# A change to a kernel

A Trainium2 kernel in raw Bass. Each change is traced through the code before it is run; then its result is given, and at the end why.

## The inputs

From the reference program:

~~~python
D_MODEL = 1024
BATCH = 1
SEQ = 256
DEPTH = 2
GRID_W = 64
HEAD_DIM = 64
ROPE_THETA = 10000.0
PLE_DIM = 256
NORM_EPS = 1e-6
NEG_INF = -1e30
Q_BLOCK = 128
A_HEADS = 4
A_Q_RANK = 256
A_KV_RANK = 128
A_NOPE = 64
A_ROPE = 32
A_V = 64
B_HEADS = 4
B_KV_HEADS = 2
C_PATTERNS = ((128, 1), (512, 4), (2048, 16))
C_HEADS_PER_GROUP = 4
C_BLOCK = 64
D_HEADS = 4
D_KV_HEADS = 2
D_HALF_WINDOW = 128
D_BLOCK = 128
N_BRANCHES = 4
BRANCH_WIDTH = 256
A_COLS = A_Q_RANK + A_KV_RANK + A_ROPE
B_COLS = (B_HEADS + 2 * B_KV_HEADS) * HEAD_DIM
C_COLS = len(C_PATTERNS) * 3 * C_HEADS_PER_GROUP * HEAD_DIM
D_COLS = (D_HEADS + 2 * D_KV_HEADS) * HEAD_DIM
GATE_COLS = N_BRANCHES * D_MODEL
IN_COLS = A_COLS + B_COLS + C_COLS + D_COLS + GATE_COLS
SPLIT_POINTS = (A_COLS, A_COLS + B_COLS, A_COLS + B_COLS + C_COLS, A_COLS + B_COLS + C_COLS + D_COLS)
D_FF = 4096
N_EXPERTS = 8
TOP_K = 2
MOE_FF = 3584
MOE_BLOCK = 128
N_DENSE = (DEPTH + 1) // 2
N_MOE = DEPTH // 2
def setup_inputs(seed: int = 0) -> dict:
    key = jax.random.key(seed)
    ks = iter(jax.random.split(key, 32))
    f32 = jnp.float32
    def w(shape, fan_in):
        return jax.random.normal(next(ks), shape, f32) * (fan_in ** -0.5)
    def gain(shape):
        return 1.0 + 0.05 * jax.random.normal(next(ks), shape, f32)
    return {
        "x": jax.random.normal(next(ks), (BATCH, SEQ, D_MODEL), f32),
        "p": jax.random.normal(next(ks), (DEPTH, BATCH, SEQ, PLE_DIM), f32),
        "w_in": w((DEPTH, D_MODEL, IN_COLS), D_MODEL),
        "a_qa_g": gain((DEPTH, A_Q_RANK)),
        "a_kva_g": gain((DEPTH, A_KV_RANK)),
        "a_w_uq": w((DEPTH, A_Q_RANK, A_HEADS * (A_NOPE + A_ROPE)), A_Q_RANK),
        "a_w_ukv": w((DEPTH, A_KV_RANK, A_HEADS * (A_NOPE + A_V)), A_KV_RANK),
        "b_q_g": gain((DEPTH, HEAD_DIM)),
        "b_k_g": gain((DEPTH, HEAD_DIM)),
        "d_sink": 0.5 * jax.random.normal(next(ks), (DEPTH, D_HEADS), f32),
        "w_branch": w((DEPTH, N_BRANCHES, BRANCH_WIDTH, D_MODEL), BRANCH_WIDTH),
        "w_out": w((DEPTH, D_MODEL, D_MODEL), D_MODEL),
        "mix_pre_g": gain((DEPTH, D_MODEL)),
        "mix_post_g": gain((DEPTH, D_MODEL)),
        "ffn_pre_g": gain((DEPTH, D_MODEL)),
        "ffn_post_g": gain((DEPTH, D_MODEL)),
        "ffn_w_gate": w((N_DENSE, D_MODEL, D_FF), D_MODEL),
        "ffn_w_up": w((N_DENSE, D_MODEL, D_FF), D_MODEL),
        "ffn_w_down": w((N_DENSE, D_FF, D_MODEL), D_FF),
        "router_w": w((N_MOE, D_MODEL, N_EXPERTS), D_MODEL),
        "router_b": 0.01 * jax.random.normal(next(ks), (N_MOE, N_EXPERTS), f32),
        "moe_w_gate": w((N_MOE, N_EXPERTS, D_MODEL, MOE_FF), D_MODEL),
        "moe_w_up": w((N_MOE, N_EXPERTS, D_MODEL, MOE_FF), D_MODEL),
        "moe_w_down": w((N_MOE, N_EXPERTS, MOE_FF, D_MODEL), MOE_FF),
        "ple_w_proj": w((DEPTH, PLE_DIM, D_MODEL), PLE_DIM),
        "ple_w_gate": w((DEPTH, D_MODEL, D_MODEL), D_MODEL),
        "ple_post_g": gain((DEPTH, D_MODEL)),
    }
def setup_inputs(seed=0):
    import zlib
    import numpy as np
    out = dict(_drawn_inputs(seed))
    spreads = {}
    factors = {'d_sink': 3.395, 'router_b': 8.0}
    for name, (base, spread) in spreads.items():
        noise = np.random.default_rng([zlib.crc32(name.encode()), seed]).standard_normal(out[name].shape)
        drawn = base * np.exp(spread * noise) if base else spread * noise
        out[name] = __import__('jax').numpy.asarray(drawn.astype(out[name].dtype))
    for name, factor in factors.items():
        out[name] = (out[name] * factor).astype(out[name].dtype)
    return out
~~~

## The kernel

This version passes the check below. Parts that the changes do not touch are left out, as marked.

~~~python
from contextlib import ExitStack
import numpy as np
import concourse.bass as bass
from concourse import mybir
ALU = mybir.AluOpType
ACT = mybir.ActivationFunctionType
AX = mybir.AxisListType
F32 = mybir.dt.float32
F32R = mybir.dt.float32r
I32 = mybir.dt.int32
P = 128
D_MODEL, SEQ, DEPTH = 1024, 256, 2
NT = SEQ // P
NK = D_MODEL // P
HD = 64
GRID_W, ROPE_THETA = 64, 10000.0
EPS, MASKED = 1e-6, -1e30
A_Q_RANK, A_KV_RANK, A_ROPE, A_NOPE, A_HEADS = 256, 128, 32, 64, 4
# ... lines 19 to 26 left out
D_FF, MOE_FF, N_EXPERTS = 4096, 3584, 8
CAP = P
PLE_DIM = 256
RING = 6
SLOT = 2048
WORK = 26176
CW = SLOT // NK
# ... lines 34 to 41 left out
def constants():
# ... lines 43 to 64 left out
    pos = np.arange(NT)[None, :] * P + p[:, None]
# ... lines 66 to 104 left out
MIXER = mixer_steps()
ROPES = [s[1] for s in MIXER if s[0] == "rope"]
NSETS = {"A": 1, "B": 1, "C": 3, "D": 1}
JOBS = [(s[2], s[3]) for s in MIXER if s[0] == "score"]
# ... lines 109 to 115 stand in the diff
    for layer in range(DEPTH):
        order += [(layer, kind, t) for kind in ("low_q", "low_kv") for t in range(NT)]
        order += [(layer, kind, t) for t in range(NT) for kind in ("post", "fpre")]
        order += [(layer, "fpost", t) for t in range(NT)]
# ... lines 120 to 122 left out
STAT = statistics()
def exchange_uses():
    uses = []
    def add(layer, *name):
        uses.append((layer,) + name)
    for layer in range(DEPTH):
        for t in range(NT):
            for b in range(2):
                add(layer, "pre", t, b)
        for s in MIXER:
            if s[0] == "z":
                add(layer, "z", s[1][0])
# ... lines 135 to 173 left out
class FeedForward:
    def __init__(self, sem):
# ... lines 176 to 179 left out
        self.down_done = sem("ff_down_done")
class ExpertPass:
    def __init__(self, sem, tag, slots, loads0):
# ... lines 183 to 189 left out
        self.down_done = sem(f"{tag}_down_done")
# ... lines 191 to 209 left out
    for layer in range(DEPTH):
# ... lines 211 to 235 left out
WHERE = {v: k for k, v in PLAN.items()}
FF_BODIES = D_FF // (2 * CW)
FF_BLOCKS = 2 * CW // P
N_FFN_BLOCKS = D_FF // P
# ... lines 240 to 242 left out
def trunk(nc, args):
# ... lines 244 to 248 left out
    with ctx:
# ... lines 250 to 260 left out
        ring = sb("ring", [P, RING, SLOT])
        ring_lo = nc.alloc_sbuf_tensor_at("ring_lo", [P, RING, SLOT], F32R, offset=ring_at)
# ... lines 263 to 266 left out
        work = sb("work", [P, WORK])
# ... lines 268 to 270 left out
        gain = sb("gain", [P, 2, D_MODEL])
# ... lines 272 to 280 left out
        rstd = sb("rstd", [P, len(STAT)])
# ... lines 282 to 292 left out
        def carve(start=0):
            at = [start]
            def take(n):
                at[0] += n
                assert at[0] <= WORK
                return work[:, at[0] - n:at[0]]
# ... lines 299 to 312 left out
        kz = take(14 * SEQ).rearrange("p (b s) -> p b s", b=14)
        staged = take(2 * NT * 384).rearrange("p (n t c) -> p n t c", n=2, t=NT)
        rot = take(2 * 384).rearrange("p (n c) -> p n c", n=2)
        qa_sb = xn[:, :, 0:384]
        mergedT = xn[:, :, :].rearrange("p t (b s) -> p (t b) s", s=SEQ)
# ... lines 318 to 324 stand in the diff
        hidden_lo = rounded("hidden_lo", 17408, [P, 4, SEQ])
        take = carve(18432)
        hidden = take(2 * SEQ)
        silu = take(4 * SEQ)
# ... lines 329 to 337 left out
        y_hi = rounded("y_hi", 23040, [P, D_MODEL])
        y_lo = rounded("y_lo", 24064, [P, D_MODEL])
# ... lines 340 to 358 left out
        ps = ctx.enter_context(nc.psum_tensor("ps", [P, 8, 512], F32))
        O_BANK = ps[:, 3, 0:SEQ]
        def acc(t):
            return ps[:, 4 + 2 * t:6 + 2 * t, :]
# ... lines 363 to 375 left out
        slot_in = [sem(f"slot{i}_loaded") for i in range(RING)]
        gain_in = [sem(f"gain{i}_loaded") for i in range(2)]
# ... lines 378 to 380 left out
        sq_done, rstd_done = sem("sumsq_done"), sem("rstd_done")
        sqb_done, rstdb_done = sem("sumsq_b_done"), sem("rstd_b_done")
        xn_done, x_done = sem("normed_ready"), sem("residual_ready")
# ... lines 384 to 388 left out
        unit_ready, egate_done, unit_done = sem("unit_ready"), sem("gate_exp_ready"), sem("unit_merged")
        mix_done = sem("mix_ready")
        ple_done, ple_gate, ple_prod = sem("ple_ready"), sem("ple_gate_ready"), sem("ple_product_ready")
        route_exp_in, route_exp, routed = sem("route_difference_ready"), sem("route_exp_ready"), sem("routed")
        overflow_ready, moe_done = sem("overflow_known"), sem("moe_done")
        dve_step, act_step, pool_step = sem("vector_step"), sem("scalar_step"), sem("pool_step")
# ... lines 395 to 397 left out
        weight_hi, weight_split = sem("weight_hi_ready"), sem("weight_split")
        ffn = FeedForward(sem)
        main_pass = ExpertPass(sem, "moe", slot_in, [(LOOPS[1] + j) // RING for j in range(RING)])
        over_pass = ExpertPass(sem, "over", [sem(f"over_slot{i}_loaded") for i in range(RING)], [0] * RING)
        over_ranked = sem("over_ranks_ready")
        def ring_slot(j):
            return (LOOPS[0] + j) % RING
        def expert_slot(j):
            return (LOOPS[1] + j) % RING
        def tile_number(layer, kind, t, b):
# ... lines 408 to 416 stand in the diff
        def loaded(eng, pos):
            eng.wait_ge(slot_in[pos % RING], 16 * (pos // RING + 1))
        def released(pos):
            what = PLAN[pos]
# ... lines 421 to 423 left out
            if kind == "gate":
                order = BRANCH_ORDER.index("ABCD"[what[2]])
                return unit_ready, UNITS * layer + 8 * order + 2 * what[3] + 2
            if kind == "branch":
                return unit_ready, UNITS * layer + 8 * BRANCH_ORDER.index("ABCD"[what[2]]) + 8
            if kind == "out":
                return mix_done, NT * (layer + 1)
# ... lines 431 to 435 left out
        def _(sp):
            w_in_v = [w_in[l].rearrange("(k p) c -> p k c", p=P) for l in range(DEPTH)]
            def load(pos):
                layer, kind, *r = PLAN[pos]
                dst, wide = slot_of(pos), None
                if kind == "z":
                    c, w = r
                    dst = dst.rearrange("p (k c) -> p k c", k=NK)[:, :, 0:w]
                    src = w_in_v[layer][:, :, c:c + w]
                elif kind == "gate":
                    c = GATE0 + r[0] * D_MODEL + r[1] * CW
                    dst = dst.rearrange("p (k c) -> p k c", k=NK)
                    src = w_in_v[layer][:, :, c:c + CW]
                else:
                    dst = dst.rearrange("p (k c) -> p k c", k=2)
                    if kind == "branch":
                        src = w_branch[layer, r[0]].rearrange("(k p) c -> p k c", p=P)
                    elif kind == "out":
                        src = w_out[layer].rearrange("(i k p) c -> i p k c", p=P, k=2)[r[0]]
                    elif kind == "proj":
                        src = ple_w_proj[layer].rearrange("(k p) c -> p k c", p=P)
                    else:
                        src = ple_w_gate[layer].rearrange("(i k p) c -> i p k c", p=P, k=2)[r[0]]
# ... lines 459 to 464 left out
                sp.dma_start(dst, src).then_inc(slot_in[pos % RING], 16)
            def loop_ended(run):
                if run is ffn:
                    sp.wait_ge(ffn.gu_ready, N_FFN_BLOCKS)
                    sp.wait_ge(ffn.down_split, 2 * FF_BODIES)
# ... lines 470 to 472 left out
            def ffn_loads(body):
                for i in range(2):
                    for j in range(3):
                        n = 3 * i + j
                        if isinstance(body, int):
                            sp.wait_ge(*released(LOOPS[0] - RING + n))
                        elif j < 2:
                            sp.wait_ge(ffn.gu_ready, (body - 1) * FF_BLOCKS + 2 * (i + 1))
                        else:
                            sp.wait_ge(ffn.down_split, (body - 1) * 2 + i + 1)
                        dst = ring[:, ring_slot(n), :].rearrange("p (k c) -> p k c", k=NK if j < 2 else 2)
                        sp.dma_start(dst, ffn_views[j][2 * body + i]).then_inc(slot_in[ring_slot(n)], 16)
            def expert_load(run, j, b, e, c):
                if isinstance(b, int) and b == 0:
                    if run is main_pass:
                        sp.wait_ge(*released(LOOPS[1] - RING + j))
# ... lines 489 to 493 left out
                src = expert_views[j // 2][e][c][j % 2]
                sp.dma_start(dst, src).then_inc(run.slots[expert_slot(j)], 16)
# ... lines 496 to 542 left out
            for t in range(NT):
                sp.wait_ge(x_done, X_COUNT(DEPTH - 1, 2, t))
# ... lines 545 to 547 left out
        def _(pool):
            step = Count(pool_step)
            gains = [g for l in range(DEPTH) for g in (mix_pre_g[l], mix_post_g[l], ffn_pre_g[l], ffn_post_g[l], ple_post_g[l])]
            def load_gain(n):
                if n >= len(gains):
                    return
                if n >= 2:
# ... lines 555 to 557 left out
                    else:
                        pool.wait_ge(x_done, X_COUNT(last_layer, {1: 0, 3: 1, 4: 2}[last], NT - 1))
                pool.dma_start(gain[:, n % 2, :], gains[n].partition_broadcast(P)).then_inc(gain_in[n % 2], 16)
# ... lines 561 to 574 left out
            def stat(layer, kind, t, width=D_MODEL):
                n = STAT[(layer, kind, t)]
                pool.wait_ge(sq_done, n + 1)
                step.up(nc.gpsimd.tensor_scalar(var[:, n:n + 1], sumsq[:, n:n + 1], 1.0 / width, EPS, ALU.mult, ALU.add))
                step.wait(pool)
                nc.gpsimd.tensor_tensor(rstd[:, n:n + 1], var[:, n:n + 1], minus_half[:, 0:1], ALU.pow).then_inc(rstd_done, 1)
# ... lines 581 to 588 left out
            for layer in range(DEPTH):
# ... lines 590 to 592 left out
                else:
                    pool.wait_ge(x_done, X_COUNT(layer - 1, 2, NT - 1))
# ... lines 595 to 615 left out
                pool.wait_ge(mix_done, NT * (layer + 1))
                pool.wait_ge(x_done, X_COUNT(layer, 0, NT - 1))
# ... lines 618 to 627 left out
        def _(pe):
# ... lines 629 to 636 left out
            def turn_tile(layer, kind, src, t):
                for b in range(2):
                    bank = bank_for(layer, kind, t, b)
                    for i in range(4):
                        c = (4 * b + i) * P
                        m = nc.tensor.transpose(bank[:, i * P:(i + 1) * P], src[:, t, c:c + P], ident)
                    m.then_inc(ex_ready, 1)
            def turn_split_tile(layer, kind, src, t):
                for b in range(2):
                    for i in range(4):
                        c = (4 * b + i) * P
                        m = nc.tensor.transpose(acc(t)[:, b, i * P:(i + 1) * P], src[:, t, c:c + P], ident)
                    m.then_inc(tile_turned, 1)
# ... lines 650 to 656 stand in the diff
                            m = mm(acc(t)[:, half, :], a[:, 2 * i + k, t * P:(t + 1) * P], w[:, k, half * 512:(half + 1) * 512],
                                   start=(i == k == n == 0), stop=(i == 3 and k == 1 and n == 2))
                return m
            def swap(layer, item):
# ... lines 661 to 695 left out
            def feed_forward(body, more=None):
                block0 = body * FF_BLOCKS
                def gate_up(j):
                    wait_from(pe, ffn.hidden_ready, block0 + j - 3)
                    if j % 2 == 0:
                        pe.wait_ge(ffn.up_gate_split, body * 4 + j + 2)
                    cols = slice((j % 2) * P, (j % 2 + 1) * P)
                    for i in range(2):
                        hi = up_gate_hi_w[:, 2 * (j // 2) + i, :].rearrange("p (k c) -> p k c", k=NK)
                        lo = ring_lo[:, ring_slot(3 * (j // 2) + i), :].rearrange("p (k c) -> p k c", k=NK)
# ... lines 706 to 709 left out
                    m.then_inc(ffn.gu_ready, 1)
                def down(j, first=False, last=False):
                    pe.wait_ge(ffn.hidden_ready, block0 + j + 1)
                    if j in (0, 2):
                        pe.wait_ge(ffn.down_split, 2 * body + j // 2 + 1)
                    jj = j % 4
                    down_product(acc, range(NT), jj, first, last).then_inc(ffn.down_done, 1)
# ... lines 717 to 728 left out
            def down_product(to, tiles, j, first, last):
                hi, lo = [w[:, j // 2, :].rearrange("p (k c) -> p k c", k=2) for w in (down_hi_w, down_lo_w)]
# ... lines 731 to 750 left out
            def expert_down(run, b, first=False, last=False):
                pe.wait_ge(run.turned_split, b + 1)
                for j in range(E_BLOCKS):
# ... lines 754 to 756 left out
                    if j % 2:
                        m.then_inc(run.down_done, 1)
# ... lines 759 to 767 left out
            def expert_chunk(run):
                def chunk(b, e, c):
                    no_chunk_before = isinstance(b, int) and b == 0
                    no_expert_before = isinstance(e, int)
                    def product(bank, j):
# ... lines 773 to 776 left out
                        hi = up_gate_hi_w[:, j, :].rearrange("p (k c) -> p k c", k=4)
                        lo = ring_lo[:, expert_slot(j), :].rearrange("p (k c) -> p k c", k=4)
# ... lines 779 to 822 left out
            for layer in range(DEPTH):
# ... lines 824 to 827 left out
                for s in MIXER:
                    if s[0] == "z":
                        c, w = s[1]
                        pos = WHERE[(layer, "z", c, w)]
# ... lines 832 to 886 left out
                    elif s[0] == "fill":
# ... lines 888 to 890 left out
                        wait_from(pe, unit_done, UNITS * layer + u - 1)
                        bank = ps[:, 6 + u % 2, :]
                        pos = WHERE[(layer, "gate", n, c // 2)]
                        loaded(pe, pos)
                        wg = slot_of(pos).rearrange("p (k c) -> p k c", k=NK)
# ... lines 896 to 898 left out
                        pos = WHERE[(layer, "branch", n)]
                        loaded(pe, pos)
                        pe.wait_ge(o_done, len(JOBS) // 2 * layer + 2 * (order + 1))
                        wb = slot_of(pos).rearrange("p (k c) -> p k c", k=2)
                        for k in range(2):
# ... lines 904 to 911 stand in the diff
                    m.then_inc(mix_done, 1)
                for t in range(NT):
                    pe.wait_ge(xn_done, 2 * NT * layer + NT + t + 1)
                    if layer % 2 == 0:
                        pe.wait_ge(x_done, X_COUNT(layer, 0, t))
                        turn_split_tile(layer, "fpre", xn, t)
                    else:
                        turn_tile(layer, "fpre", xn, t)
                if layer % 2 == 0:
                    pe.wait_ge(tile_split, tile_number(layer, "fpre", NT - 1, 1) + 1)
# ... lines 922 to 925 left out
                else:
                    emptied(layer, "fpre", NT - 1, 1)
# ... lines 928 to 953 left out
                pos = WHERE[(layer, "proj")]
# ... lines 955 to 963 left out
                for t in range(NT):
                    for i in range(4):
                        if t == 0 and i % 2 == 0:
                            turned = i // 2
                            pe.wait_ge(x_done, X_COUNT(layer, 1, turned))
# ... lines 969 to 974 left out
        def _(act):
            copy, activation = nc.scalar.copy, nc.scalar.activation
# ... lines 977 to 980 left out
            def square(which, src, rubbish):
                n = STAT[which]
                wait_from(act, sq_done, n)
                activation(rubbish, src, ACT.Square, accum_out=sumsq[:, n:n + 1]).then_inc(sq_done, 1)
            def turned_tile(layer, kind, t):
                for b in range(2):
                    bank = taken(layer, kind, t, b).rearrange("p (i s) -> p i s", i=4)
                    copy(hT[:, 4 * b:4 * b + 4, t * P:(t + 1) * P], bank).then_inc(ex_done, 1)
            def tile_his(layer, kind, t):
                for b in range(2):
                    act.wait_ge(tile_turned, tile_number(layer, kind, t, b) + 1)
                    copy(hT_hi[:, 4 * b:4 * b + 4, t * P:(t + 1) * P], acc(t)[:, b, :].rearrange("p (i s) -> p i s", i=4))\
                        .then_inc(tile_hi, 1)
            def merged_his(layer, u):
                act.wait_ge(unit_done, UNITS * layer + u + 1)
                copy(hT_hi[:, u % 8, :], mergedT[:, u % 8, :]).then_inc(merged_hi, 1)
# ... lines 997 to 1003 stand in the diff
                        bank = taken(layer, "swap", item, u)
                        dst = qaT if item == "Aq" else kaT
                        copy(dst[0:A_QK, 2 * u:2 * u + 2, :], bank[0:A_QK, :].rearrange("p (h s) -> p h s", h=2)).then_inc(ex_done, 1)
                elif item == "An":
                    for u, (a, n) in enumerate(((0, 2), (2, 1))):
                        bank = taken(layer, "swap", item, u)
                        copy(lowT[:, a:a + n, :], bank[:, 0:n * SEQ].rearrange("p (h s) -> p h s", h=n)).then_inc(ex_done, 1)
                elif item[-1] == "q":
                    a = 0 if item[0] in "BD" else 2 + 2 * int(item[1])
                    bank = taken(layer, "swap", item, 0)
                    copy(qT[:, a:a + 2, :], bank.rearrange("p (h s) -> p h s", h=2)).then_inc(ex_done, 1)
                else:
                    bank = taken(layer, "swap", item, 0)
                    act.wait_ge(kz_zero, layer + 1)
                    for half in range(2):
                        r = slice(half * HD, (half + 1) * HD)
                        if item[0] in "BD":
                            ins = copy(kz[r, half, :], bank[r, 0:SEQ])
# ... lines 1022 to 1025 left out
            def up_gate_his(i, body):
                for n in range(2):
                    j = 3 * i + n
                    act.wait_ge(slot_in[ring_slot(j)], ((LOOPS[0] + j) // RING + 1 + body) * 16)
                    copy(up_gate_hi_w[:, 2 * i + n, :], ring[:, ring_slot(j), :]).then_inc(ffn.up_gate_hi, 1)
            def silus(body, last=False):
                block0 = body * FF_BLOCKS
                for j in range(FF_BLOCKS):
                    if j % 2 == 0:
                        n = 3 * (j // 2) + 2
                        act.wait_ge(slot_in[ring_slot(n)], ((LOOPS[0] + n) // RING + 1 + body) * 16)
                        wait_from(act, ffn.down_done, block0 + j - 2)
                        copy(down_hi_w[:, j // 2, :], ring[:, ring_slot(n), :]).then_inc(ffn.down_hi, 1)
                    act.wait_ge(ffn.gu_ready, block0 + j + 1)
                    wait_from(act, ffn.hidden_ready, block0 + j - 3)
                    activation(silu[:, j, :], ps[:, j, SEQ:2 * SEQ], ACT.Silu).then_inc(ffn.silu_ready, 1)
# ... lines 1042 to 1045 left out
            def expert_his(run, b, j):
                slot = expert_slot(j)
                act.wait_ge(run.slots[slot], (run.loads0[j] + 1 + b) * 16)
                if j < 4:
                    copy(up_gate_hi_w[:, j, :], ring[:, slot, :]).then_inc(run.up_gate_hi, 1)
                else:
                    wait_from(act, run.down_done, 2 * (b - 1) + j - 3)
                    copy(down_hi_w[:, j - 4, :], ring[:, slot, :]).then_inc(run.down_hi, 1)
# ... lines 1054 to 1057 left out
            def turned_his(run, b):
                act.wait_ge(run.turned, b + 1)
                copy(hidden_hi[:, :, 0:CAP], TURN_BANK.rearrange("p (j n) -> p j n", j=E_BLOCKS)).then_inc(run.turned_hi, 1)
            def tokens(run, b, e, half, first):
# ... lines 1062 to 1064 left out
                copy(tokens_hi[:, 4 * half:4 * half + 4, :], GATHER[half].rearrange("p (k n) -> p k n", k=4)).then_inc(run.tokens_hi, 1)
            def routing(run, e, first):
# ... lines 1067 to 1070 left out
                copy(cur_spread[:, :], SPREAD_BANK[:, 0:SEQ]).then_inc(run.spread_ready, 1)
            def y_his(run, e):
                act.wait_ge(run.down_done, 2 * (e + 1) * E_CHUNKS)
                activation(y_hi[:, :], acc(0).rearrange("p b c -> p (b c)"), ACT.Copy, scale=cur_g).then_inc(run.y_hi_done, 1)
            def expert_chunk(run):
                def chunk(b, e, c):
# ... lines 1077 to 1098 left out
                    copy(e_up, UP_BANK).then_inc(run.up_copied, 1)
# ... lines 1100 to 1109 left out
            for layer in range(DEPTH):
# ... lines 1111 to 1115 left out
                for s in MIXER:
                    if s[0] == "z":
                        c, w = s[1]
                        bank = taken(layer, "z", c)
                        copy(z[:, :, c:c + w], bank.rearrange("p (t s) -> p t s", t=NT)[:, :, 0:w]).then_inc(ex_done, 1)
# ... lines 1121 to 1127 left out
                    elif s[0] == "project_a":
                        for t in range(NT):
# ... lines 1130 to 1132 left out
                            copy(qa_sb[:, t, :], bank[:, 0:384]).then_inc(ex_done, 1)
                            bank = taken(layer, "kva", t)
                            copy(kva[:, t, :], bank).then_inc(ex_done, 1)
# ... lines 1136 to 1146 left out
                    elif s[0] == "turn":
                        _, j, b, h = s
                        for g in range(NSETS[b]):
# ... lines 1150 to 1152 left out
                            copy(pT[:, n % NPT, :, :], bank.rearrange("p (k s) -> p k s", k=NT)).then_inc(ex_done, 1)
                    elif s[0] == "pv" and s[3] % 2:
                        _, j, b, h = s
                        act.wait_ge(pv_done, SETS * layer + SET0[j + 1])
                        copy(oT[:, 2 * BRANCH_ID[b] + h // 2, :], O_BANK).then_inc(o_done, 1)
                    elif s[0] == "fill":
                        u = s[1]
                        act.wait_ge(unit_ready, UNITS * layer + u + 1)
                        wait_from(act, unit_done, UNITS * layer + u - 1)
                        activation(egate[:, u % 2, :], ps[:, 6 + u % 2, 0:SEQ], ACT.Exp, scale=-1.0).then_inc(egate_done, 1)
                        if u > UNITS - NK:
                            merged_his(layer, u - 1)
# ... lines 1165 to 1182 stand in the diff
                    silus(FF_BODIES - 1, last=True)
                    act.wait_ge(ffn.down_done, N_FFN_BLOCKS)
                    for t in range(NT):
                        square((layer, "fpost", t), acc(t).rearrange("p b c -> p (b c)"), junk)
                else:
                    bank = taken(layer, "logits")
                    copy(lg, bank[:, 0:NT * 8].rearrange("p (t e) -> p t e", t=NT)).then_inc(ex_done, 1)
# ... lines 1190 to 1192 left out
                    copy(rank, bank[:, 0:24].rearrange("p (t e) -> p t e", t=3)).then_inc(ex_done, 1)
# ... lines 1194 to 1200 left out
                    for t in range(NT):
                        square((layer, "fpost", t), fsum[:, t, :], junk)
                bank = taken(layer, "pt")
                copy(pleT, bank.rearrange("p (k s) -> p k s", k=2)).then_inc(ex_done, 1)
                weight_his(layer, "ple", 0)
                for t in range(NT):
                    for half in range(2):
                        bank = taken(layer, "proj", t, half)
                        copy(proj[:, t, half * 512:(half + 1) * 512], bank).then_inc(ex_done, 1)
# ... lines 1210 to 1215 left out
                for t in range(NT):
                    act.wait_ge(ple_done, NT * layer + t + 1)
                    activation(xn[:, t, :], acc(t).rearrange("p b c -> p (b c)"), ACT.Sigmoid).then_inc(ple_gate, 1)
                    act.wait_ge(ple_prod, NT * layer + t + 1)
                    square((layer, "ple", t), xn[:, t, :], junk)
                    if layer + 1 < DEPTH:
                        act.wait_ge(x_done, X_COUNT(layer, 2, t))
                        square((layer + 1, "pre", t), x[:, t, :], junk)
        @block.vector
        def _(dve):
            step = Count(dve_step)
            v = nc.vector
            def link(ins, s=None):
                s = s or step
                s.up(ins)
                s.wait(dve)
            def normed(layer, kind, g, t):
                n, k = 5 * layer + g, STAT[(layer, kind, t)]
                dve.wait_ge(gain_in[n % 2], 16 * (n // 2 + 1))
                dve.wait_ge(rstd_done, k + 1)
                v.scalar_tensor_tensor(out=xn[:, t, :], in0=x[:, t, :], scalar=rstd[:, k:k + 1], in1=gain[:, n % 2, :],
                                       op0=ALU.mult, op1=ALU.mult).then_inc(xn_done, 1)
# ... lines 1238 to 1247 stand in the diff
                    part = (slice(None), slice(4 * b, 4 * b + 4), slice(t * P, (t + 1) * P))
                    v.tensor_tensor(hT_lo[part], acc(t)[:, b, :].rearrange("p (i s) -> p i s", i=4), hT_hi[part], ALU.subtract)\
                        .then_inc(tile_split, 1)
            def merged_los(layer, u):
                c = u % 8
                dve.wait_ge(merged_hi, NK * layer + c + 1)
                v.tensor_tensor(hT_lo[:, c, :], mergedT[:, c, :], hT_hi[:, c, :], ALU.subtract).then_inc(merged_split, 1)
# ... lines 1255 to 1261 stand in the diff
                n = heads * width
                cos, sin = tab[table][:, 0, t, :], tab[table][:, 1, t, :]
                a = rot[:, 0, 0:n].rearrange("p (h d) -> p h d", h=heads)
                b = rot[:, 1, 0:n].rearrange("p (h d) -> p h d", h=heads)
                link(v.tensor_tensor(a, src, cos.unsqueeze(1).broadcast_to([P, heads, width]), ALU.mult))
                for g in range(groups):
                    for i in range(2):
                        to = slice((2 * g + i) * half, (2 * g + i + 1) * half)
                        of = slice((2 * g + 1 - i) * half, (2 * g + 2 - i) * half)
                        link(v.tensor_tensor(b[:, :, to], src[:, :, of], sin[:, to].unsqueeze(1).broadcast_to([P, heads, half]), ALU.mult))
                if dst is None:
                    return a, b
                return v.tensor_tensor(dst, a, b, ALU.add)
# ... lines 1275 to 1283 left out
            def rope(layer, item):
                r = stage(layer, item)
                b = item[0]
                if b == "A":
                    for t in range(NT):
                        rv = r[:, t, :].rearrange("p (h d) -> p h d", h=A_HEADS)
                        if item == "Aq":
                            if t == 0:
                                dve.wait_ge(ex_done, USE[(layer, "kva", NT - 1)] + 1)
                            src = qa_sb[:, t, :].rearrange("p (h d) -> p h d", h=A_HEADS)
                            link(rotate(src[:, :, A_NOPE:A_QK], rv[:, :, A_NOPE:A_QK], "a", t, A_HEADS, 1))
                            last = v.tensor_copy(rv[:, :, 0:A_NOPE], src[:, :, 0:A_NOPE])
                        else:
                            src = z[:, t, A_Q_RANK + A_KV_RANK:B0].unsqueeze(1)
# ... lines 1298 to 1314 left out
                for t in range(NT):
                    src = z[:, t, col:col + heads * HD].rearrange("p (h d) -> p h d", h=heads)
# ... lines 1317 to 1328 left out
            def softmax(layer, j, b, h):
# ... lines 1330 to 1347 left out
                src = peak[:, i, :, 0]
                if b == "C":
                    link(v.tensor_reduce(top[:, i, :], peak[:, i, :, :], AX.X, ALU.max))
                    src = top[:, i, :]
                if b == "D":
                    link(v.tensor_scalar(top[:, i, :], src, scale, sink[:, h:h + 1], ALU.mult, ALU.max))
                    v.tensor_scalar(bias[:, i, :], top[:, i, :], -1.0, None, ALU.mult).then_inc(bias_done, 1)
                else:
                    v.tensor_scalar(bias[:, i, :], src, -scale, None, ALU.mult).then_inc(bias_done, 1)
# ... lines 1357 to 1364 left out
            def up_gate_los(i, body):
                for n in range(2):
                    slot = ring_slot(3 * i + n)
                    dve.wait_ge(ffn.up_gate_hi, 4 * body + 2 * i + n + 1)
                    v.tensor_tensor(ring_lo[:, slot, :], ring[:, slot, :], up_gate_hi_w[:, 2 * i + n, :], ALU.subtract)\
                        .then_inc(ffn.up_gate_split, 1)
            def hiddens(body, last=False):
                block0 = body * FF_BLOCKS
                for j in range(FF_BLOCKS):
                    if j % 2 == 0:
                        dve.wait_ge(ffn.down_hi, body * 2 + j // 2 + 1)
                        wait_from(dve, ffn.down_done, block0 + j - 2)
                        v.tensor_tensor(down_lo_w[:, j // 2, :], ring[:, ring_slot(3 * (j // 2) + 2), :], down_hi_w[:, j // 2, :],
                                        ALU.subtract).then_inc(ffn.down_split, 1)
                    h, hi, lo = hidden[:, j % 2, :], hidden_hi[:, j, :], hidden_lo[:, j, :]
                    dve.wait_ge(ffn.silu_ready, block0 + j + 1)
                    wait_from(dve, ffn.down_done, block0 + j - 3)
                    wait_from(dve, ffn.hidden_ready, block0 + j)
                    v.tensor_tensor(h, silu[:, j, :], ps[:, j, 0:SEQ], ALU.mult).then_inc(ffn.hidden_step, 1)
                    steps = block0 * 2 + 2 * j
                    dve.wait_ge(ffn.hidden_step, steps + 1)
                    v.tensor_copy(hi, h).then_inc(ffn.hidden_step, 1)
                    dve.wait_ge(ffn.hidden_step, steps + 2)
                    v.tensor_tensor(lo, h, hi, ALU.subtract).then_inc(ffn.hidden_ready, 1)
# ... lines 1389 to 1392 left out
            def expert_los(run, b, j):
                slot = expert_slot(j)
# ... lines 1395 to 1421 left out
            def add_back(run, e):
                for t in range(NT):
                    dve.wait_ge(run.back, 2 * e + t + 1)
                    v.tensor_tensor(fsum[:, t, :], fsum[:, t, :], BACK[t].rearrange("p b c -> p (b c)"), ALU.add).then_inc(run.added, 1)
# ... lines 1426 to 1471 left out
            def route():
# ... lines 1473 to 1485 left out
                v.tensor_tensor(r(2), r(1), r(0), ALU.subtract).then_inc(route_exp_in, 1)
# ... lines 1487 to 1493 left out
                v.tensor_tensor(chosen, first, second, ALU.add).then_inc(routed, 1)
# ... lines 1495 to 1500 left out
            for layer in range(DEPTH):
# ... lines 1502 to 1504 left out
                for s in MIXER:
# ... lines 1506 to 1520 left out
                    elif s[0] == "norm_a":
                        r = stage(layer, "An")
                        for t in range(NT):
                            for kind, a, w in (("low_q", 0, A_Q_RANK), ("low_kv", A_Q_RANK, A_KV_RANK)):
                                k = STAT[(layer, kind, t)]
                                dve.wait_ge(rstd_done, STAT[(layer, "low_kv", NT - 1)] + 1)
                                ins = v.scalar_tensor_tensor(out=r[:, t, a:a + w], in0=z[:, t, a:a + w], scalar=rstd[:, k:k + 1],
# ... lines 1528 to 1533 left out
                    elif s[0] == "fill":
                        u = s[1]
                        n, c = UNITS * layer + u, u % 8
                        e = egate[:, u % 2, :]
                        dve.wait_ge(egate_done, n + 1)
                        link(v.tensor_scalar(e, e, 1.0, None, ALU.add))
                        link(v.reciprocal(e, e))
                        up = ps[:, 6 + u % 2, SEQ:2 * SEQ]
                        if u < 8:
                            v.tensor_tensor(mergedT[:, c, :], up, e, ALU.mult).then_inc(unit_done, 1)
                        else:
                            link(v.tensor_tensor(e, up, e, ALU.mult))
                            v.tensor_tensor(mergedT[:, c, :], mergedT[:, c, :], e, ALU.add).then_inc(unit_done, 1)
                        if u > UNITS - NK:
                            merged_los(layer, u - 1)
# ... lines 1549 to 1566 stand in the diff
                    route()
                    link(v.memset(fsum, 0.0))
                    dve.wait_ge(overflow_ready, 1)
                    expert_pass(main_pass)
                    more = dve.value_load(overflow[0:1, 0:1], min_val=0, max_val=1)
                    with dve.If(more > 0):
                        v.tensor_scalar(rank, rank, float(-CAP), None, ALU.add).then_inc(over_ranked, 1)
# ... lines 1574 to 1576 left out
                    for t in range(NT):
                        residual(layer, "fpost", 3, t, fsum[:, t, :], xn[:, t, :])
                weight_los(layer, "ple", 0)
                weight_los(layer, "ple", 1)
                tile_los(layer, "xt", 0)
                weight_los(layer, "ple", 2)
                weight_los(layer, "ple", 3)
                tile_los(layer, "xt", 1)
                for t in range(NT):
                    n = NT * layer + t
# ... lines 1587 to 1592 stand in the diff
_INS = ["x", "p", "w_in", "a_qa_g", "a_kva_g", "a_w_uq", "a_w_ukv", "b_q_g", "b_k_g", "d_sink", "w_branch", "w_out",
        "mix_pre_g", "mix_post_g", "ffn_pre_g", "ffn_post_g", "ffn_w_gate", "ffn_w_up", "ffn_w_down",
        "router_w", "router_b", "moe_w_gate", "moe_w_up", "moe_w_down", "ple_w_proj", "ple_w_gate", "ple_post_g"]
def kernel(**inputs):
    import concourse.bacc as bacc
# ... lines 1598 to 1606 left out
    args.append(nc.dram_tensor("out_0_dram", (1, SEQ, D_MODEL), F32, kind="ExternalOutput").ap())
# ... lines 1608 to 1610 left out
~~~

## The check

Each version is built for the chip and then run in the instruction-level simulator with its race detector on. The run must end, and the outputs must be finite and agree with the reference within bounds. A version can fail by a data race, a semaphore race, a deadlock, NaN or inf, wrong values, a read of memory that it has not written, or a refusal by the build. The simulator fills memory that was never written with NaN and refuses most reads of bytes that still belong to an earlier tile. The race detector takes semaphore waits and drains, with what follows from them, as order. Queue order serves between TensorE's matmuls and transposes, except in the row-tile case below; on another engine it does not order a compute instruction's write after an earlier compute instruction's read, whatever the distance. It also counts as data races, when nothing orders them, two engines on one PSUM bank and 32-partition quadrant, reads included; two matmuls from different row tiles of one tiling mode into one bank and quadrant; and two Pool instructions in which different Q7 cores both read or both write the same 16 partitions, the cores being counted from each operand's start partition. A wait on an engine's compute instruction covers its earlier compute instructions. Most reads of SBUF or PSUM bytes last written under another tensor's name are refused, padding included.

## Change 1, to the kernel above

~~~diff
--- before.py
+++ after.py
@@ -109,7 +109,7 @@
 SET0 = [sum(NSETS[b] for b, _ in JOBS[:j]) for j in range(len(JOBS) + 1)]
 SETS = SET0[-1]
 UNITS = 32
-OUT_SPLITS = (26, 28, 30, 31)
+OUT_SPLITS = (25, 27, 29)
 STAGED = [s[1] for s in MIXER if s[0] == "rope" or s == ("swap", "An")]
 def statistics():
     order = [(0, "pre", t) for t in range(NT)]
@@ -318,7 +318,6 @@
         up_gate_hi_w = rounded("up_gate_hi_w", 0, [P, 4, SLOT])
         proj = work[:, 0:2048].rearrange("p (t d) -> p t d", t=NT)
         junk = work[:, 4096:4096 + D_MODEL]
-        junk_late = work[:, 10240:10240 + D_MODEL]
         down_hi_w = rounded("down_hi_w", 8192, [P, 2, SLOT])
         down_lo_w = rounded("down_lo_w", 12288, [P, 2, SLOT])
         hidden_hi = rounded("hidden_hi", 16384, [P, 4, SEQ])
@@ -408,9 +407,7 @@
             return 2 * SPLIT_TILES.index((layer, kind, t)) + b
         def weight_number(layer, kind, i):
             return 8 * layer + (4 if kind == "ple" else 0) + i
-        def weight_hi_of(kind, i):
-            if kind == "out":
-                return up_gate_hi_w[:, i, :]
+        def weight_hi_of(i):
             return down_hi_w[:, i, :] if i < 2 else down_lo_w[:, i - 2, :]
         def slot_of(pos):
             return ring[:, pos % RING, :]
@@ -650,7 +647,7 @@
             def split_product(layer, kind, i, t):
                 pos = WHERE[(layer, kind, i)]
                 pe.wait_ge(weight_split, weight_number(layer, kind, i) + 1)
-                hi, lo = [w.rearrange("p (k c) -> p k c", k=2) for w in (weight_hi_of(kind, i), ring_lo[:, pos % RING, :])]
+                hi, lo = [w.rearrange("p (k c) -> p k c", k=2) for w in (weight_hi_of(i), ring_lo[:, pos % RING, :])]
                 for k in range(2):
                     for n, (a, w) in enumerate(((hT_hi, hi), (hT_hi, lo), (hT_lo, hi))):
                         for half in range(2):
@@ -904,8 +901,9 @@
                             m = mm(bank[:, SEQ:2 * SEQ], wb[:, k, c * P:(c + 1) * P], oT[:, 2 * n + k, :],
                                    start=(k == 0), stop=(k == 1))
                         m.then_inc(unit_ready, 1)
-                pe.wait_ge(unit_done, UNITS * (layer + 1))
-                for t in range(NT):
+                for t in range(NT):
+                    if t == 1:
+                        pe.wait_ge(unit_done, UNITS * (layer + 1))
                     for i in range(4):
                         pe.wait_ge(merged_split, NK * layer + 2 * i + 2)
                         m = split_product(layer, "out", i, t)
@@ -997,7 +995,7 @@
             def weight_his(layer, kind, i):
                 pos = WHERE[(layer, kind, i)]
                 loaded(act, pos)
-                copy(weight_hi_of(kind, i), slot_of(pos)).then_inc(weight_hi, 1)
+                copy(weight_hi_of(i), slot_of(pos)).then_inc(weight_hi, 1)
             def swapped(layer, item):
                 if item in ("Aq", "Ak"):
                     for u in range(2):
@@ -1165,18 +1163,20 @@
                         if u in OUT_SPLITS:
                             weight_his(layer, "out", OUT_SPLITS.index(u))
                 merged_his(layer, UNITS - 1)
+                weight_his(layer, "out", 3)
+                if layer % 2 == 0:
+                    up_gate_his(0, 0)
                 for t in range(NT):
                     act.wait_ge(mix_done, NT * layer + t + 1)
-                    square((layer, "post", t), acc(t).rearrange("p b c -> p (b c)"), junk_late)
+                    square((layer, "post", t), acc(t).rearrange("p b c -> p (b c)"), junk)
                     act.wait_ge(x_done, X_COUNT(layer, 0, t))
-                    square((layer, "fpre", t), x[:, t, :], junk_late)
+                    square((layer, "fpre", t), x[:, t, :], junk)
                 for t in range(NT):
                     if layer % 2 == 0:
                         tile_his(layer, "fpre", t)
                     else:
                         turned_tile(layer, "fpre", t)
                 if layer % 2 == 0:
-                    up_gate_his(0, 0)
                     silus(0)
                     with act.Fori(1, FF_BODIES - 1) as body:
                         silus(body)
@@ -1238,10 +1238,10 @@
             def residual(layer, kind, g, t, src, tmp):
                 n, k = 5 * layer + g, STAT[(layer, kind, t)]
                 dve.wait_ge(gain_in[n % 2], 16 * (n // 2 + 1))
+                link(v.tensor_tensor(tmp, src, gain[:, n % 2, :], ALU.mult))
                 dve.wait_ge(rstd_done, k + 1)
-                link(v.scalar_tensor_tensor(out=tmp, in0=src, scalar=rstd[:, k:k + 1], in1=gain[:, n % 2, :],
-                                            op0=ALU.mult, op1=ALU.mult))
-                v.tensor_tensor(x[:, t, :], x[:, t, :], tmp, ALU.add).then_inc(x_done, 1)
+                v.scalar_tensor_tensor(out=x[:, t, :], in0=tmp, scalar=rstd[:, k:k + 1], in1=x[:, t, :],
+                                       op0=ALU.mult, op1=ALU.add).then_inc(x_done, 1)
             def tile_los(layer, kind, t):
                 for b in range(2):
                     dve.wait_ge(tile_hi, tile_number(layer, kind, t, b) + 1)
@@ -1255,7 +1255,7 @@
             def weight_los(layer, kind, i):
                 slot = WHERE[(layer, kind, i)] % RING
                 dve.wait_ge(weight_hi, weight_number(layer, kind, i) + 1)
-                v.tensor_tensor(ring_lo[:, slot, :], ring[:, slot, :], weight_hi_of(kind, i), ALU.subtract).then_inc(weight_split, 1)
+                v.tensor_tensor(ring_lo[:, slot, :], ring[:, slot, :], weight_hi_of(i), ALU.subtract).then_inc(weight_split, 1)
             def rotate(src, dst, table, t, heads, groups):
                 width = src.shape[2]
                 half = width // groups // 2
@@ -1549,18 +1549,22 @@
                         if u in OUT_SPLITS:
                             weight_los(layer, "out", OUT_SPLITS.index(u))
                 merged_los(layer, UNITS - 1)
+                weight_los(layer, "out", 3)
+                if layer % 2 == 0:
+                    up_gate_los(0, 0)
                 flat = lambda t: acc(t).rearrange("p b c -> p (b c)")
                 for t in range(NT):
+                    dve.wait_ge(mix_done, NT * layer + t + 1)
                     residual(layer, "post", 1, t, flat(t), post_tmp[:, t, :])
                     normed(layer, "fpre", 2, t)
                 if layer % 2 == 0:
                     for t in range(NT):
                         tile_los(layer, "fpre", t)
-                    up_gate_los(0, 0)
                     hiddens(0)
                     with dve.Fori(1, FF_BODIES - 1) as body:
                         hiddens(body)
                     hiddens(FF_BODIES - 1, last=True)
+                    dve.wait_ge(ffn.down_done, N_FFN_BLOCKS)
                     for t in range(NT):
                         residual(layer, "fpost", 3, t, flat(t), post_tmp[:, t, :])
                 else:
@@ -1587,6 +1591,7 @@
                     dve.wait_ge(ple_gate, n + 1)
                     e = xn[:, t, :]
                     v.tensor_tensor(e, e, proj[:, t, :], ALU.mult).then_inc(ple_prod, 1)
+                    dve.wait_ge(ple_prod, n + 1)
                     residual(layer, "ple", 4, t, e, post_tmp[:, t, :])
                     if layer + 1 < DEPTH:
                         normed(layer + 1, "pre", 0, t)
~~~

### Trace

1. The hunks, in order.
 - `OUT_SPLITS` goes from (26, 28, 30, 31) to (25, 27, 29).
 - `junk_late`, work columns 10240 to 11263, is dropped.
 - `weight_hi_of(i)` now always gives `down_hi_w`/`down_lo_w`, work columns 8192 to 16383. The "out" weights used `up_gate_hi_w`, columns 0 to 8191.
 - `split_product` follows that signature.
 - On PE, the wait for `unit_done` moves from before both tiles to `t == 1`.
 - On ACT, `weight_his` follows the signature; "out" weight 3 and `up_gate_his(0, 0)` come after the last unit; the two squares write `junk`.
 - On DVE, `residual` multiplies by the gain before the `rstd_done` wait, then does one multiply-add.
 - `weight_los` follows the signature.
 - On DVE, "out" weight 3 and `up_gate_los(0, 0)` move up, and waits on `mix_done` and `ffn.down_done` are added.
 - On DVE, a wait on `ple_prod` is added.

2. Weight counts. `weight_number` gives 8*layer + i for "out". The new order is i = 0, 1, 2 at u = 25, 27, 29, then 3 after `merged_his(layer, UNITS - 1)`. ACT and DVE keep the same order, so `weight_hi` and `weight_split` reach 1, 2, 3, 4 in layer 0 and 9 to 12 in layer 1. `pe.wait_ge(weight_split, weight_number(layer, kind, i) + 1)` matches these values.

3. Can the earlier split starve? At u = 29 ACT has already signalled egate 29, so DVE can raise `unit_done` to 30. PE's unit 31 waits for `unit_done` u - 1 = 30, so `unit_ready` can reach 32 while ACT stands in `weight_his` for i = 2. Even a slot freed at 32 is therefore freed. For u = 25 and u = 27 the same reckoning gives 28 and 30. The order of PLAN's tail is left out. If each branch's first gate loads before its branch weights and "out" 0 to 3 come last, the releases needed are 24 and 26. The printed lines show no cycle.

4. PE's first tile. `acc(0)` is `ps[:, 4:6, :]`; the units use `ps[:, 6 + u % 2, :]`, banks 6 and 7. Tile 0 can therefore start without all units merged. Its first chunk waits for `merged_split` 2, which DVE raises at u = 26, after `merged_hi` from ACT. That covers the earlier work of both engines. Tile 1 uses banks 6 and 7 and waits for `unit_done` 32. The last chunk of tile 0 also needs `merged_split` 8, and so unit 31. The move closes.

5. SBUF regions. `up_gate_his(0, 0)` writes `up_gate_hi_w[:, 0:2, :]`, columns 0 to 4095. `junk` covers 4096 to 5119, inside `up_gate_hi_w[:, 2, :]`. The "out" weights are elsewhere now, so PE's tile 1 product does not read under `junk`. The previous version already overwrote columns 0 to 8191 by u = 31, so mixer buffers there were dead. For 8192 to 16383 from u = 25 the mixer carve is left out, so what lived there cannot be stated.

6. The early gate/up split. `up_gate_his(0, 0)` waits on ring loads LOOPS[0] and LOOPS[0]+1, which SP issues after `released(LOOPS[0] - RING + n)`. Even if that were `mix_done`, PE's two tiles need only the four "out" splits and the merged chunks, and all of those precede this call on ACT and DVE. No cycle appears. `ring_lo` slots for n = 0, 1 differ from those of the four positions before LOOPS[0].

7. `residual`, operands. `link(v.tensor_tensor(tmp, src, gain[:, n % 2, :], ALU.mult))` has at most one PSUM input. The following `scalar_tensor_tensor` has SBUF inputs only, and `link` orders its read of `tmp`. The arithmetic is (src*gain)*rstd + x, the same value up to rounding. The instructions are legal.

8. `residual`, order for "post", layer 0, t = 0. Which wait stands between ACT's read and DVE's read of the accumulator?
 - PE: `m.then_inc(mix_done, 1)` brings `mix_done` to 1.
 - ACT: `act.wait_ge(mix_done, NT * layer + t + 1)` passes at 1, then `square((layer, "post", t), acc(t)...)` reads banks 4 and 5 on 128 partitions.
 - DVE: `dve.wait_ge(mix_done, NT * layer + t + 1)` passes at the same 1, then the gain wait, then the multiply reads `flat(0)`, the same banks 4 and 5, all quadrants.
 - `dve.wait_ge(rstd_done, k + 1)` now comes after that multiply.

 Previously the read of `src` stood behind `rstd_done`. That semaphore is raised by Pool's pow, which follows `pool.wait_ge(sq_done, n + 1)`, which ACT's square raises. This chain put ACT's read before DVE's. With the multiply ahead of the wait, the chain no longer covers it.

9. Does another wait close it? The gain wait concerns a Pool DMA. On DVE the preceding `up_gate_los(0, 0)` waits for `ffn.up_gate_hi`, which ACT raises before its square. In the other direction, ACT's square waits for `mix_done`, the tile's own completion, and for nothing that DVE does in this residual. Neither engine's read is ordered with the other's. The Trainium skill's page on PSUM says that two different engines among TensorE, ScalarE and VectorE on one bank and quadrant at once collide, reads against reads included. The check counts that as a data race. The suspicion holds, and both reads start from the same semaphore value.

10. The same pattern elsewhere.
 - "post" t = 1: banks 6 and 7, both engines gated by `mix_done` 2.
 - "fpost" of layer 0: ACT does `act.wait_ge(ffn.down_done, N_FFN_BLOCKS)` and squares `acc(t)`; DVE does `dve.wait_ge(ffn.down_done, N_FFN_BLOCKS)` and multiplies `flat(t)`. Nothing orders them.
 - "ple": `src` is `xn[:, t, :]` in SBUF. ACT's square and DVE's multiply both only read it, after `ple_prod`. This one closes.
 - "fpost" of the expert layer: the read of `fsum` no longer sits behind `rstd_done`. DVE's own adds wrote `fsum`, and any wait between would be in left-out lines, so this stays open.

11. Weighing. Counts, operand legality and progress show no fault in the printed lines. The new lifetime of columns 8192 to 16383 rests on left-out lines. Step 8 is certain from printed lines: the added `mix_done` wait orders DVE after PE but not after ACT, and both engines read one PSUM bank and quadrant unordered. It occurs in layer 0, ahead of "fpost" and of the expert layer. The forecast is a data race in the form of a PSUM bank conflict between ScalarE's square and VectorE's gain multiply.

Verdict before the run: it fails with a data race (chance of passing: 3 in 100).

### Result

The version failed with a data race.

~~~text
PsumBankConflict: PSUM bank conflict (core 0): DVE READ(ps) and the earlier Activation READ(ps) both use PSUM bank 4, partitions 0-31, and nothing orders them: the earlier instruction is Activation instruction #165 and engine DVE is only synchronized with Activation instructions through #164.
Prior Instruction I-6904 : ACT Activation wait:S[sumsq_done]>=6 out=[dt.float32@work_54_set+4096:[[26176, 128], [1, 1024]], dt.float32@sumsq_64_set+6:[[28, 128], [1, 1]]] in=[dt.float32@ps_set+2048:[[4096, 128], [1, 1024]], 0, 1, 0] func=ActivationFunctionType.Square  update:S[sumsq_done]++1
Current Instruction I-9092 : DVE TensorTensor wait:S[gain1_loaded]>=16 out=[dt.float32@work_54_set+17984:[[26176, 128], [1, 1024]]] in=[dt.float32@ps_set+2048:[[4096, 128], [1, 1024]], dt.float32@gain_56_set+1024:[[2048, 128], [1, 1024]]] op=AluOpType.mult  update:S[vector_step]++1
~~~

## Trying a fix

Step 8 found this: instruction #165 is ACT's square for "post", t = 0; DVE, synchronized through #164, multiplies from bank 4. A repair can put the square's completion first; a `sq_done` wait in `residual` supplies it, and also covers step 10's "fpost".

~~~diff
--- before.py
+++ after.py
@@ -1239,4 +1239,5 @@
                 n, k = 5 * layer + g, STAT[(layer, kind, t)]
                 dve.wait_ge(gain_in[n % 2], 16 * (n // 2 + 1))
+                dve.wait_ge(sq_done, k + 1)
                 link(v.tensor_tensor(tmp, src, gain[:, n % 2, :], ALU.mult))
                 dve.wait_ge(rstd_done, k + 1)
~~~

`square` number k raises `sq_done` to k + 1, so the multiply follows ACT's read while still preceding the `rstd_done` wait. Pool already waits for this same count, and each square needs nothing from its own residual, so no cycle appears. Later squares wait for the earlier count, so no semaphore race. The remaining risk is a hidden second fault, mainly the new lifetime of columns 8192 to 16383, which rests on left-out lines. Chance of passing: 84 in 100.

The patched version passed the check.

The run confirms that the wait removes the reported conflict and that nothing it hid fails the check; the patched version was not run on a chip. It cures the fault, but adds more order than needed: for "ple", square and multiply only read `xn` in SBUF, and their possible overlap is given up. The multiply still precedes the `rstd_done` wait. "fpost" of layer 0 is covered by the same line, though no run tested it alone.

## Why change 1 failed

The rule is that ScalarE and VectorE must not be on one PSUM bank and quadrant at once, two reads included. The check states it, and the Trainium skill's PSUM page agrees: such reads mostly return wrong data and the run ends with status 1004. On hardware the reads would collide whenever both are in the same bank and quadrant at the same time. In the first kernel the bank read came after `dve.wait_ge(rstd_done, k + 1)`, behind Pool's wait for the square.

The trace in hindsight. The forecast was right. Step 8 decided it, and step 9 holds in finding no other wait between the two reads.

One detail of step 1 is false: on DVE, "out" weight 3 does not move up. It was split at u = 31, ahead of `merged_los(layer, UNITS - 1)`, and now follows it; only `up_gate_los(0, 0)` moves up. The forecast does not rest on this.

Steps 3, 5 and 6 rested partly on left-out lines of PLAN and the mixer carve. The patched version leaves the "out" splits, columns 8192 to 16383 and the early gate/up split as change 1 has them, and it passed, so their doubts are settled for this check.

Step 10's second fault, layer 0's "fpost", was not reached in the failing run. Its doubt about `fsum` in the expert layer is not settled for change 1 alone: the patched version puts the `sq_done` wait before that multiply too, and the square it waits for reads the same `fsum`.

To carry over. When an engine's PSUM read is moved ahead of a semaphore wait, check whether that wait, through other engines, was all that kept it apart from another engine's access, read or write, to the same bank and 32-partition quadrant; a wait on the producing matmul does not order two readers.
